# A change to a kernel

A Trainium2 kernel in Tile for eight cores. Each change is traced through the code before it is run; then its result is given, and at the end why.

## The inputs

From the reference program:

~~~python
D_MODEL = 1024
BATCH = 1
SEQ = 1024
DEPTH = 1
GRID_W = 64
CTX_LEN = 256
EPS = 1e-6
RG_WIDTH = D_MODEL
RG_BLOCKS = 16
RG_BLOCK = RG_WIDTH // RG_BLOCKS
RG_C = 8.0
CONV_W = 4
CONV_PAD_LEFT = 2
ML_WIDTH = D_MODEL
ML_HEADS = 4
ML_HEAD_DIM = ML_WIDTH // ML_HEADS
ML_QKV_BLOCK = 4
ML_CHUNK = 64
N_IN = 2 * RG_WIDTH + 2 * ML_WIDTH + 2 * D_MODEL
D_FF = int(math.ceil(8 * D_MODEL / 3 / 256)) * 256
kernel_name = "hybrid_rglru_mlstm_dit_block"
~~~

## The kernel

This version passes the check below. Parts that the changes do not touch are left out, as marked.

~~~python
from contextlib import ExitStack
import ml_dtypes
import numpy as np
import concourse.bass as bass
import concourse.tile as tile
from concourse import mybir
BF = mybir.dt.bfloat16
F32 = mybir.dt.float32
FR = mybir.dt.float32r
AF = mybir.ActivationFunctionType
ALU = mybir.AluOpType
AX = mybir.AxisListType
# ... lines 13 to 17 left out
NEG = -1.0e30
NJ = 11
D_FF = 2816
def input_shard_spec():
# ... lines 22 to 31 left out
        "ml_norm_g": (None, ALL),
        "ml_skip": (None, ALL),
# ... lines 34 to 41 stand in the diff
        f32[d, :, 0:128] = ok
        f32[d, 127 if d == 0 else 0, 128:256] = 1.0
        p = np.array([0, 1] + [2 + n for n in range(8)]) if d == 0 else np.array([1, 0] + [9 - n for n in range(8)])
        before = p[:, None] < p[None, :]
# ... lines 46 to 53 stand in the diff
    sb[:, 128:256] = 1.0
    sb[:, 256:288] = (i[:, None] // 4) == np.arange(32)[None, :]
    return f32.reshape(256, -1), b16.reshape(256, -1).astype(bf), idf, sb.astype(bf)
def kernel(tc, ins, outs):
    nc = tc.nc
    V, S, P, T, Y = nc.vector, nc.scalar, nc.gpsimd, nc.tensor, nc.sync
    pid = nc.partition_id()
    d = pid % 2
    par = (pid // 2) * 2 + (1 - d)
# ... lines 63 to 68 left out
    with es:
        ps = es.enter_context(tc.psum_pool(name="ps", bufs=8))
        K = es.enter_context(tc.sbuf_pool(name="keep", bufs=1))
        es.enter_context(tc.manual_schedule(engines={ET.PE, ET.Activation, ET.DVE, ET.Pool}))
        A = es.enter_context(tc.sbuf_pool(name="arena", bufs=1))
        def bank(dt=F32, shape=None):
            return ps.tile(shape or [128, 512], dt, name="bank", tag="bank")
        def at(kb, shape, dt, name, bufs=None):
            return A.tile(shape, dt, name=name, offset=int(kb * 1024), bufs=bufs)
        def exchange(dst, src, stream, **pat):
            with tc.collective(replica_groups=GROUP, shared_outs=[dst], sems=1, stream=stream) as cc:
                (r,) = cc.sems
                inc = cc.remote_dma_broadcast_einops(dst, src, remote_sem=r, **pat)
                cc.wait_inc(r, inc, acquire=[dst])
        hp = pid // 2
        cst = K.tile([128, 288], BF, name="cst")
        S.dma_start(out=cst[:], in_=t_cs[:, :])
        identb, onesb, bmask = cst[:, 0:128], cst[:, 128:256], cst[:, 256:288]
# ... lines 87 to 92 left out
        rgw = at(41, [128, 2, 2, 128], BF, "rgw")
        V.memset(rgw[:], 0.0)
        epsf = K.tile([128, 1], F32, name="epsf")
        V.memset(epsf[:], EPS)
        ss = K.tile([128, 3], F32, name="ss")
        V.memset(ss[:], 1.0)
        onesf = K.tile([128, 128], F32, name="onesf")
        V.memset(onesf[:], 1.0)
        S.dma_start(out=va[0:8, :], in_=ins["c"][0].rearrange("(k p) -> k p", p=128))
# ... lines 102 to 108 stand in the diff
        wmv = ins["w_mod"][0].rearrange("(k p) n -> p k n", p=128)
        Y.dma_start(out=wmA[:], in_=wmv[:, :, bass.ds(pid * 256, 256)])
        Y.dma_start(out=va[16:18, :], in_=ins["b_mod"][0, bass.ds(pid * 256, 256)].rearrange("(k p) -> k p", p=128))
        Y.dma_start(out=va[18:26, :], in_=ins["norm1_g"][0].rearrange("(k p) -> k p", p=128))
        xa = at(0, [128, 10, 1024], BF, "xa")
        win = ins["w_in"][0].rearrange("(k p) n -> p k n", p=128)
        w1 = at(28, [128, 8, 256], BF, "w1")
        identf = K.tile([128, 128], F32, name="identf")
        for s in range(10):
            if s == 2:
                Y.dma_start(out=identf[:], in_=t_ci[:, :])
            if s == 4:
                Y.dma_start(out=w1[:], in_=win[:, :, bass.ds(hp * 256 + 2048, 256)])
            Y.dma_start(out=xa[:, s, :], in_=xv[8 * s : 8 * s + 8, :, :] if s < 8 else ins["ctx"][0, 128 * (s - 8) : 128 * (s - 7), :])
        w1r = at(156.25, [128, 8, 128], BF, "w1r")
        Y.dma_start(out=w1r[:], in_=win[:, :, bass.ds(pid * 128, 128)])
        Y.dma_start(out=vb[19:21, :], in_=ins["rg_lambda"][0])
        for b in range(2):
            Y.dma_start(out=vb[4 + 4 * b : 8 + 4 * b, :], in_=ins["ml_conv_w"][0, :, bass.ds(hp * 256 + b * 128, 128)])
        Y.dma_start(out=vb[13:15, :], in_=ins["ml_conv_b"][0, bass.ds(hp * 256, 256)].rearrange("(b n) -> b n", b=2))
# ... lines 129 to 135 left out
        for q, nm in enumerate(("ml_wq", "ml_wk", "ml_wv")):
            Y.dma_start(out=w4[:, q], in_=ins[nm][0, bass.ds(hp * 64, 64)].rearrange("(b n) i o -> (n i) b o", b=2))
        wgt = K.tile([128, 2, 2, 3, 2, 4], BF, name="wgt")
        for g, nm in enumerate(("ml_wi", "ml_wf")):
            for q in range(2):
                for b in range(2):
                    Y.dma_start(
                        out=wgt[:, g, q, :, b],
                        in_=ins[nm][0, q].rearrange("(q r) h -> r q h", q=3)[bass.ds(hp * 256 + 128 * b, 128)],
                    )
        for g, nm in enumerate(("rg_wa", "rg_wx")):
            for b in range(2):
                Y.dma_start(
                    out=rgw[b * 64 : b * 64 + 64, :, g, b * 64 : b * 64 + 64],
                    in_=ins[nm][0, :, b].rearrange("d i o -> i d o"),
                )
# ... lines 152 to 160 stand in the diff
        Y.dma_start(out=va2[12:20, :], in_=ins["final_norm_g"][:].rearrange("(k p) -> k p", p=128))
        ub = at(136, [128, 2, 1288], FR, "ub")
        rb = at(188.5, [128, 1288], BF, "rb")
        z8 = K.tile([128, 8], F32, name="z8")
        P.memset(z8[:], 0.0)
        for t in (ub[:, 0], ub[:, 1], rb[:]):
            P.tensor_copy(t[:, 0:2], z8[:, 0:2])
            P.tensor_copy(t[:, 1026:1029], z8[:, 0:3])
            P.tensor_copy(t[:, 1285:1288], z8[:, 0:3])
        pv = bank(BF, [128, 128])
        T.transpose(pv[:], va[:], identb)
        junk = at(173.25, [128, 1024], BF, "junk")
        V.scalar_tensor_tensor(junk[:], x_t[:], 1.0, x_t[:], op0=ALU.mult, op1=ALU.mult, accum_out=ss[:, 0:1])
# ... lines 174 to 176 left out
        S.activation(sil[:].rearrange("p k c -> p c k"), vA[:, 0:16].rearrange("p (c k) -> p c k", c=2), AF.Silu)
        mmine = K.tile([128, 5], F32, name="mmine")
        rs = mmine[:, 4:5]
        S.activation(rs, ss[:, 0:1], AF.Sqrt, scale=1.0 / 1024, bias=epsf[:])
# ... lines 181 to 192 left out
        gat32 = at(48, [128, 8, 1280], FR, "gat32")
        gat = at(88, [128, 8, 1280], BF, "gat")
        def xtile(s):
            pt = bank(BF, [128, 8, 128])
            for k in range(8):
                T.transpose(pt[:, k, :], xa[:, s, k * 128 : k * 128 + 128], identb)
            (V.tensor_copy if s % 2 else S.copy)(gat32[:, :, 128 * s : 128 * s + 128], pt[:])
# ... lines 200 to 203 left out
        P.dma_start(out=wmB[:], in_=wmv[:, :, bass.ds(pid * 512 + 2048, 512)])
        w2 = at(108, [128, 8, 4, 128], BF, "w2")
# ... lines 206 to 212 left out
        g1n, g2n, gfn = vA[:, 18:26], vA[:, 36:44], vA[:, 44:52]
        s1 = K.tile([128, 8, 2], F32, name="s1")
        for c in range(2):
            V.scalar_tensor_tensor(s1[:, :, c], mv[:, 8:16, c], 1.0, g1n, op0=ALU.add, op1=ALU.mult)
        shb = K.tile([128, 8, 2], BF, name="shb")
        wl = at(116, [128, 8, 384], FR, "wl")
        wc = at(128, [128, 8, 256], FR, "wc")
        wcr = at(169.25, [128, 8, 128], FR, "wcr")
# ... lines 221 to 226 left out
        rsb = at(183.5, [128, 1280], F32, "rsb")
# ... lines 228 to 232 left out
        pb = bank()
# ... lines 234 to 236 left out
        bias = K.tile([128, 3, 2], F32, name="bias")
        V.tensor_copy(bias[:, 0:2], pb[:, 0:4].rearrange("p (j c) -> p j c", c=2))
        def gat_scale(eng, k):
            eng.tensor_tensor(gat[:, k, :], gat32[:, k, :], rsb[:], op=ALU.mult)
        def evac(o, hh):
            n = 256 if hh == 2 else 512
            t = at(191.25, [128, 512], F32, "ev", bufs=2)
            V.tensor_tensor(t[:, 0:n], o[:, 0:n], rsb[:, 512 * hh : 512 * hh + n], op=ALU.mult)
            return t[:, 0:n]
        def proj(b, hh):
            n = 256 if hh == 2 else 512
            o = bank()
            for k in range(8):
                w = wl[:, k, b * 128 : b * 128 + 128] if hh < 2 else wc[:, k, b * 128 : b * 128 + 128] if b < 2 else wcr[:, k, :]
                T.matmul(o[:, 0:n], w, gat32[:, k, 512 * hh : 512 * hh + n], start=(k == 0), stop=(k == 7))
            t = evac(o, hh)
            bi = bias[:, b, (1 if hh == 2 else 0) : (2 if hh == 2 else 1)]
            if hh == 2:
                dst = ub[:, b, 1029:1285] if b < 2 else rb[:, 1029:1285]
                S.activation(dst, t, AF.Identity, bias=bi)
            elif b < 2:
                S.activation(ub[:, b, 2 + 512 * hh : 2 + 512 * hh + 512], t, AF.Identity, bias=bi)
            else:
                dst = rb[:, 2:1026].rearrange("p (r c) -> p c r", c=64)[:, 32 * hh : 32 * hh + 32, :]
                S.activation(dst, t.rearrange("p (c r) -> p c r", r=16), AF.Identity, bias=bi)
        proj(0, 0)
        for s in range(6, 8):
# ... lines 264 to 324 stand in the diff
                        None,
# ... lines 326 to 355 stand in the diff
            if len(sent) > 1:
                tc.add_manual_dep(
# ... lines 358 to 360 left out
        def mat(kb, nm, name):
            t = at(kb, [128, 8, 1024], BF, name)
            for h in range(4):
# ... lines 364 to 370 stand in the diff
            for g in range(2):
                bulk(t[:, :, g, :], fsrc[:, :, g * D_FF + 256 * j : g * D_FF + 256 * j + 256])
            wfi[j] = t
        gofs = [8, 16, 24, 32, 40, 112]
        wfo = {}
        def ffn_out(j):
            n = 4 if j < 5 else 2
            t = at(gofs[j], [128, n, 1024], BF, f"wfo{j}")
            for a in range(0, n, 2):
                r0 = 512 * j + 128 * a
# ... lines 381 to 387 stand in the diff
            for j in range(4):
                T.matmul(o[:, 0:n], cdr[:, j, :] if i == 0 else cdm[:, i - 1, j, :], buf[:, base + j : base + j + n], start=(j == 0), stop=(j == 3))
# ... lines 390 to 413 stand in the diff
        gpm = K.tile([128, 8, 10, 2], F32, name="gpm")
# ... lines 415 to 430 stand in the diff
                T.matmul(pb2[:, 2 * b : 2 * b + 2], w2[:, k, b, :], shb[:, k, :], start=(k == 0), stop=(k == 7))
# ... lines 432 to 436 left out
        thr = [big[:, 0, :], big[:, 2, :]]
        thi = [big[:, 1, :], big[:, 3, :]]
# ... lines 439 to 450 stand in the diff
        xs = at(130.5, [128, 1024], BF, "xs")
        P.tensor_scalar(xs[:], xcb[:].rearrange("p b t -> p (b t)")[:, bass.ds(d * 1280 + 256, 1024)], ngh[:, 1:2], None, op0=ALU.mult)
        kw = at(178.4375, [128, 10, 256], BF, "kw")
        def do_qt(b, hh):
            o = bank()
            T.matmul(o[:], mqk[:, b, :], xc[:, b, 256 + 512 * hh : 768 + 512 * hh], start=True, stop=True)
            V.tensor_copy(qt[:, b, 512 * hh : 512 * hh + 512], o[:])
        def do_vx(cc):
# ... lines 459 to 467 stand in the diff
                c = 2 * cc + c2
# ... lines 469 to 495 stand in the diff
        fx = K.tile([128, 10], F32, name="fx")
# ... lines 497 to 504 stand in the diff
        S.activation(dum[:], epsf[:], AF.Exp)
        li = K.tile([128, 10], F32, name="li")
# ... lines 507 to 518 stand in the diff
        totb = K.tile([10, 128], F32, name="totb")
        V.tensor_copy(totb[:], o[0:10, 0:128])
        do_vx(0)
        o2 = bank()
        T.matmul(o2[:, 0:10], tri, lf[:], start=True, stop=False)
        T.matmul(o2[:, 0:10], totb[:], bef, start=False, stop=True)
        xrb = at(132.5, [128, 1280], BF, "xrb")
        for seg in (2, 0, 1):
            o, n = conv(rb[:], 0, seg)
            p0 = segpos[seg]
            S.activation(xrb[:, p0 : p0 + n], o[:, 0:n], AF.Identity, bias=rgcb)
        Bc = K.tile([128, 10], F32, name="Bc")
# ... lines 531 to 557 stand in the diff
        V.tensor_scalar(Mp[:], Mp[:], 0.0, None, op0=ALU.max)
        Mi = K.tile([128, 10], F32, name="Mi")
        V.tensor_tensor(Mi[:], Mp[:], Mend[:], op=ALU.max)
        Mt = K.tile([128, 10], F32, name="Mt")
        V.tensor_tensor(Mt[:], Mp[:], Ml[:], op=ALU.max)
        nMt = K.tile([128, 10], F32, name="nMt")
        V.tensor_scalar(nMt[:], Mt[:], -1.0, None, op0=ALU.mult)
        D = K.tile([128, 4, 10], F32, name="D")
        V.tensor_tensor(D[:, 1], Gc[:], Mi[:], op=ALU.subtract)
        V.tensor_tensor(D[:, 0], Mp[:], Mt[:], op=ALU.subtract)
# ... lines 568 to 587 stand in the diff
            for n in range(4):
                c = 2 + 4 * hh + n
                S.activation(W[:, 4 * hh + n, :], o[:, n * 128 : (n + 1) * 128], AF.Exp, bias=Gc[:, c : c + 1])
            sc = bank()
            for n in range(4):
                c = 4 * hh + n
                for b in range(2):
                    T.matmul(
                        sc[:, n * 128 : (n + 1) * 128],
                        xc[:, b, 256 + c * 128 : 256 + (c + 1) * 128],
                        qt[:, b, c * 128 : (c + 1) * 128],
# ... lines 599 to 637 stand in the diff
            Cp, Cn = Cs[(i + 1) % 2], Cs[i % 2]
            if i < 9:
                for b in range(2):
                    o = bank()
                    T.matmul(o[:, 0:257], kwf[:, bass.ds(n * 256 + b * 128, 128)], vxf[:, bass.ds(n * 257, 257)], start=True, stop=True)
                    if i == 0:
                        V.tensor_copy(Cn[:, b, :], o[:, 0:257])
                    else:
                        V.scalar_tensor_tensor(Cn[:, b, :], Cp[:, b, :], D[:, 3, bass.ds(n, 1)], o[:, 0:257], op0=ALU.mult, op1=ALU.add)
            if i >= 2:
                m = n - 2
                oi = bank()
                T.matmul(oi[:, 0:257], PTf[:, bass.ds(m * 128, 128)], vxf[:, bass.ds(n * 257, 257)], start=True, stop=False)
                for b in range(2):
                    T.matmul(oi[:, 0:257], qtb[:, b, bass.ds(m * 128, 128)], Cp[:, b, :], start=False, stop=(b == 1))
                dn = K.tile([128, 1], F32, name="dn", bufs=2)
                V.scalar_tensor_tensor(dn[:], oi[:, 256:257], -1.0, D[:, 2, bass.ds(n, 1)], op0=ALU.mult, op1=ALU.max)
                V.tensor_tensor(dn[:], dn[:], oi[:, 256:257], op=ALU.max)
                V.reciprocal(dn[:], dn[:])
# ... lines 657 to 684 stand in the diff
        V.scalar_tensor_tensor(s2[:], mvB[:, 16:24, 0], 1.0, g2n, op0=ALU.add, op1=ALU.mult)
# ... lines 686 to 696 stand in the diff
        ag = at(177.0, [128, 4, 2], F32, "ag")
# ... lines 698 to 702 left out
        S.activation(hr[:], ag[:, :, 1], AF.Sqrt, bias=epsf[:])
# ... lines 704 to 708 left out
        for h in range(2):
            o = bank(BF, [128, 4, 128])
            for m in range(4):
                mm = 4 * h + m
                T.transpose(o[:, m, :], hn[:, mm // 2, (mm % 2) * 128 : (mm % 2) * 128 + 128], identb)
            V.tensor_tensor(yml[:, 4 * h : 4 * h + 4, :], o[:], bal[:, 4 * h : 4 * h + 4, 0, :], op=ALU.mult)
            V.tensor_tensor(yml[:, 4 * h : 4 * h + 4, :], yml[:, 4 * h : 4 * h + 4, :], bal[:, 4 * h : 4 * h + 4, 1, :], op=ALU.add)
        mix = at(136.0, [128, 8, 128], BF, "mix")
        mrg = at(138.0, [128, 8, 128], F32, "mrg")
        for h in range(2):
            o = bank()
# ... lines 720 to 727 stand in the diff
            o = bank()
            for m in range(4):
                mm = 4 * h + m
# ... lines 731 to 737 stand in the diff
        x1 = at(154.25, [128, 8, 128], F32, "x1")
        sqb = at(158.25, [128, 8, 128], BF, "sqb")
        osum = bank()
        for mm in range(9):
            if mm < 8:
                h, m = divmod(mm, 4)
                if m == 0:
                    o = bank()
                for k in range(8):
                    T.matmul(o[:, m * 128 : (m + 1) * 128], wo[:, k, mm * 128 : (mm + 1) * 128], mix[:, k, :], start=(k == 0), stop=(k == 7))
                V.scalar_tensor_tensor(x1[:, mm, :], o[:, m * 128 : (m + 1) * 128], gate1h[:, mm : mm + 1], xT[:, mm, :], op0=ALU.mult, op1=ALU.add)
                S.activation(sqb[:, mm, :], x1[:, mm, :], AF.Square)
            if mm > 0:
                T.matmul(osum[:, 0:128], onesb, sqb[:, mm - 1, :], start=(mm == 1), stop=(mm == 8))
        ffn_out(3)
        ffn_out(4)
        r2 = at(176.25, [128, 128], F32, "r2")
        S.activation(r2[:], osum[:, 0:128], AF.Sqrt, scale=1.0 / 1024, bias=epsf[:])
        V.reciprocal(r2[:], r2[:])
        hT = at(160.25, [128, 8, 128], BF, "hT")
        for m in range(8):
            z = at(172.75, [128, 128], F32, "z", bufs=3)
            V.scalar_tensor_tensor(z[:], x1[:, m, :], s2[:, m : m + 1], r2[:], op0=ALU.mult, op1=ALU.mult)
            S.activation(hT[:, m, :], z[:], AF.Identity, bias=sh2[:, m : m + 1])
        S.activation(dum[:], epsf[:], AF.Silu)
        act = at(162.25, [128, 2 * NJ, 128], BF, "act")
        for j in range(NJ):
# ... lines 765 to 771 left out
            S.activation(sg[:], o[:, 0:256], AF.Silu)
            V.tensor_tensor(act[:, 2 * j : 2 * j + 2, :].rearrange("p a t -> p (a t)"), sg[:], o[:, 256:512], op=ALU.mult)
        for j in range(6):
            if j not in wfo:
                ffn_out(j)
        S.activation(dum[:], epsf[:], AF.Sqrt)
        x2 = at(168.75, [128, 8, 128], F32, "x2")
# ... lines 779 to 797 stand in the diff
        fin = at(174.25, [128, 1024], BF, "fin")
        V.tensor_scalar(fin[:, 0:512], oT[0][:].rearrange("p a t -> p (a t)"), r3[:], None, op0=ALU.mult)
        S.activation(fin[:, 512:1024], oT[1][:].rearrange("p a t -> p (a t)"), AF.Copy, scale=r3[:])
        oall = at(48, [128, 8, 1024], BF, "oall")
        exchange(oall[:], fin[:], "out", repeat="R p f -> S p R f")
# ... lines 803 to 805 left out
~~~

## The check

Each version is built for the chip and then run in the instruction-level simulator with its race detector on. The run must end, and the outputs must be finite and agree with the reference within bounds. A version can fail by a data race, a semaphore race, a deadlock, NaN or inf, wrong values, a read of memory that it has not written, or a refusal by the build. The simulator fills memory that was never written with NaN and refuses most reads of bytes that still belong to an earlier tile. Tile gives a tile its slot at its first write; tiles of one tag take their slots in the order in which the code first writes them, while other ready work may be reordered; a deadlock over slots is found when the kernel is built. The race detector takes semaphore waits and drains, with what follows from them, as order. Queue order serves between TensorE's matmuls and transposes, except in the row-tile case below; on another engine it does not order a compute instruction's write after an earlier compute instruction's read, whatever the distance. It also counts as data races, when nothing orders them, two engines on one PSUM bank and 32-partition quadrant, reads included; two matmuls from different row tiles of one tiling mode into one bank and quadrant; and two Pool instructions in which different Q7 cores both read or both write the same 16 partitions, the cores being counted from each operand's start partition. A wait on an engine's compute instruction covers its earlier compute instructions. Most reads of SBUF or PSUM bytes last written under another tensor's name are refused, padding included.

## Change 1, to the kernel above

~~~diff
--- before.py
+++ after.py
@@ -34,8 +34,8 @@
     }
 def _consts():
     bf = ml_dtypes.bfloat16
-    f32 = np.zeros((2, 128, 128 + 128 + 100 + 10), np.float32)
-    b16 = np.zeros((2, 128, 1024), np.float32)
+    f32 = np.zeros((2, 128, 128 + 128 + 100 + 10 + 2), np.float32)
+    b16 = np.zeros((2, 128, 512), np.float32)
     i = np.arange(128)
     for d in range(2):
         ok = (i[:, None] <= i[None, :]) if d == 0 else (i[:, None] >= i[None, :])
@@ -46,8 +46,8 @@
         f32[d, :, 256:356] = np.where(before.T, 0.0, NEG).reshape(1, 100)
         f32[d, :10, 356:366] = before
         mst = np.where(ok, 0.0, NEG)
-        b16[d, :, 0:512] = np.tile(mst.T, (1, 4))
-        b16[d, :, 512:1024] = np.tile(mst, (1, 4))
+        f32[d, :, 366 + (1 - d)] = NEG
+        b16[d, :, :] = np.tile(mst, (1, 4))
     idf = np.eye(128, dtype=np.float32)
     sb = np.zeros((128, 128 + 128 + 32), np.float32)
     sb[:, 0:128] = np.eye(128)
@@ -102,7 +102,7 @@
         S.dma_start(out=va[8:16, :], in_=ins["c_ctx"][:].rearrange("(k p) -> k p", p=128))
         dum = K.tile([128, 1], F32, name="dum")
         S.activation(dum[:], epsf[:], AF.Silu)
-        x_t = K.tile([128, 1024], BF, name="x_t")
+        x_t = at(175.25, [128, 1024], BF, "x_t")
         xv = ins["x"][0].rearrange("(r c) e -> c r e", c=64)
         Y.dma_start(out=x_t[:], in_=xv[bass.ds(pid * 8, 8), :, :])
         wmA = at(24, [128, 8, 256], BF, "wmA")
@@ -152,9 +152,9 @@
         gbias = K.tile([128, 2], BF, name="gbias")
         Y.dma_start(out=gbias[:, 0:1], in_=ins["ml_bi"][0, 0, :].partition_broadcast(128))
         Y.dma_start(out=gbias[:, 1:2], in_=ins["ml_bf"][0, 0, :].partition_broadcast(128))
-        dcf = at(44, [128, 366], F32, "dcf")
+        dcf = at(44, [128, 368], F32, "dcf")
         Y.dma_start(out=dcf[:], in_=t_cf[bass.ds(d * 128, 128), :])
-        dcb = at(46, [128, 1024], BF, "dcb")
+        dcb = at(46, [128, 512], BF, "dcb")
         Y.dma_start(out=dcb[:], in_=t_cb[bass.ds(d * 128, 128), :])
         Y.dma_start(out=va2[0:4, :], in_=ins["b_mod"][0, bass.ds(pid * 512 + 2048, 512)].rearrange("(k p) -> k p", p=128))
         Y.dma_start(out=va2[4:12, :], in_=ins["norm2_g"][0].rearrange("(k p) -> k p", p=128))
@@ -264,61 +264,34 @@
             xtile(s)
         proj(1, 0)
         for s in range(8, 10):
-            S.activation(junk[:], xa[:, s, :], AF.Square, accum_out=ss[:, s - 7 : s - 6])
+            xtile(s)
+        for k in range(8):
+            S.activation(wc[:, k], w1[:, k], AF.Copy, scale=s1[:, k, 1:2])
+        for s in range(8, 10):
+            V.scalar_tensor_tensor(junk[:], xa[:, s, :], 1.0, xa[:, s, :], op0=ALU.mult, op1=ALU.mult, accum_out=ss[:, s - 7 : s - 6])
         rsc = K.tile([128, 2], F32, name="rsc")
         S.activation(rsc[:], ss[:, 1:3], AF.Sqrt, scale=1.0 / 1024, bias=epsf[:])
         V.reciprocal(rsc[:], rsc[:])
-        for s in range(8, 10):
-            xtile(s)
-        o = bank()
-        for r_ in range(2):
-            T.matmul(o[:, r_ * 128 : (r_ + 1) * 128], rsc[:, r_ : r_ + 1].to_broadcast([128, 128]), identf[:], start=True, stop=True)
-        S.copy(rsb[:, 1024:1280], o[:, 0:256])
-        for k in range(8):
-            S.activation(wc[:, k], w1[:, k], AF.Copy, scale=s1[:, k, 1:2])
-        S.activation(dum[:], epsf[:], AF.Silu)
-        for k in range(5):
-            gat_scale(P, k)
         pvb = bank(BF, [128, 128])
         T.transpose(pvb[:], vb[:], identb)
         vB = K.tile([128, 128], F32, name="vB")
         V.tensor_copy(vB[:], pvb[:])
         rgcb, mlcb = vB[:, 12:13], vB[:, 13:15]
-        proj(0, 1)
-        cdr = at(36, [128, 4, 128], BF, "cdr")
-        cdm = at(32, [128, 2, 4, 128], FR, "cdm")
-        for b in range(2):
-            for j in range(4):
-                V.tensor_scalar(cdm[:, b, j, :], identb, vB[:, 4 + 4 * b + j : 5 + 4 * b + j], None, op0=ALU.mult)
-        proj(1, 1)
         bdn = at(37, [128, 3, 2, 32, 4], BF, "bdn")
         for q in range(3):
             for b in range(2):
-                V.tensor_tensor(
+                P.tensor_tensor(
                     bdn[:, q, b],
                     w4[:, q, b, :].unsqueeze(1).to_broadcast([128, 32, 4]),
                     bmask.unsqueeze(2).to_broadcast([128, 32, 4]),
                     op=ALU.mult,
                 )
         bd = [[bdn[:, q, b].rearrange("p n o -> p (n o)") for b in range(2)] for q in range(3)]
-        proj(0, 2)
-        pb = bank()
-        for k in range(8):
-            T.matmul(pb[:, 0:2], w1r[:, k, :], shb[:, k, :], start=(k == 0), stop=(k == 7))
-        V.tensor_copy(bias[:, 2], pb[:, 0:2])
-        for k in range(8):
-            V.tensor_scalar(wl[:, k, 256:384], w1r[:, k], s1[:, k, 0:1], None, op0=ALU.mult)
-        pbt = bank(BF, [128, 6, 128])
-        for q in range(3):
-            for b in range(2):
-                T.transpose(pbt[:, 2 * q + b, :], bd[q][b], identb)
-        bdt = at(38.5, [128, 6, 128], BF, "bdt")
-        V.tensor_copy(bdt[:], pbt[:])
         wgo = K.tile([128, 3, 2, 4, 2, 2], BF, name="wgo")
         for g in range(2):
             for b in range(2):
                 for q in range(3):
-                    V.tensor_scalar(
+                    P.tensor_scalar(
                         wgo[:, q, b, :, :, g],
                         wgt[:, g, :, q, b].rearrange("p d h -> p h d"),
                         1.0 / 32 if q == 1 else 0.5,
@@ -326,30 +299,55 @@
                         op0=ALU.mult,
                     )
         wgf = wgo[:].rearrange("p q b h d g -> p q b (h d g)")
+        cdr = at(36, [128, 4, 128], BF, "cdr")
+        for j in range(4):
+            P.tensor_scalar(cdr[:, j, :], identb, vB[:, j : j + 1], None, op0=ALU.mult)
+        xT = K.tile([128, 8, 128], BF, name="xT")
+        P.tensor_copy(xT[:], gat32[:, :, bass.ds(pid * 128, 128)])
+        proj(0, 1)
+        cdm = at(32, [128, 2, 4, 128], FR, "cdm")
+        for b in range(2):
+            for j in range(4):
+                V.tensor_scalar(cdm[:, b, j, :], identb, vB[:, 4 + 4 * b + j : 5 + 4 * b + j], None, op0=ALU.mult)
+        o = bank()
+        for r_ in range(2):
+            T.matmul(o[:, r_ * 128 : (r_ + 1) * 128], rsc[:, r_ : r_ + 1].to_broadcast([128, 128]), identf[:], start=True, stop=True)
+        S.copy(rsb[:, 1024:1280], o[:, 0:256])
+        for k in range(6):
+            gat_scale(P, k)
+        S.activation(dum[:], epsf[:], AF.Silu)
+        proj(0, 2)
+        pbt = bank(BF, [128, 6, 128])
+        for q in range(3):
+            for b in range(2):
+                T.transpose(pbt[:, 2 * q + b, :], bd[q][b], identb)
+        bdt = at(38.5, [128, 6, 128], BF, "bdt")
+        V.tensor_copy(bdt[:], pbt[:])
+        proj(1, 1)
+        pb = bank()
+        for k in range(8):
+            T.matmul(pb[:, 0:2], w1r[:, k, :], shb[:, k, :], start=(k == 0), stop=(k == 7))
+        V.tensor_copy(bias[:, 2], pb[:, 0:2])
+        for k in range(8):
+            V.tensor_scalar(wl[:, k, 256:384], w1r[:, k], s1[:, k, 0:1], None, op0=ALU.mult)
         proj(1, 2)
         pg = bank()
         for b in range(2):
             T.matmul(pg[:, 32 * b : 32 * b + 16], bdt[:, b, :], wgf[:, 0, b, :], start=True, stop=False)
             T.matmul(pg[:, 32 * b : 32 * b + 16], bdt[:, 2 + b, :], wgf[:, 1, b, :], start=False, stop=True)
             T.matmul(pg[:, 32 * b + 16 : 32 * b + 32], bdt[:, 4 + b, :], wgf[:, 2, b, :], start=True, stop=True)
-        gxu = K.tile([128, 64], FR, name="gxu")
+        gxu = K.tile([128, 64], BF, name="gxu")
         V.tensor_copy(gxu[:], pg[:, 0:64])
         pqk = bank()
         for b in range(2):
             T.matmul(pqk[:, b * 128 : (b + 1) * 128], bdt[:, b, :], bdt[:, 2 + b, :], start=True, stop=True)
         mqk = at(40, [128, 2, 128], FR, "mqk")
         V.tensor_scalar(mqk[:], pqk[:, 0:256].rearrange("p (b n) -> p b n", b=2), 1.0 / 16, None, op0=ALU.mult)
-        bdv = at(43, [128, 2, 128], FR, "bdv")
-        for b in range(2):
-            V.tensor_copy(bdv[:, b, :], bd[2][b])
-        for j in range(4):
-            V.tensor_scalar(cdr[:, j, :], identb, vB[:, j : j + 1], None, op0=ALU.mult)
-        gbf = K.tile([128, 2], F32, name="gbf")
-        V.tensor_copy(gbf[:], gbias[:])
-        hb = K.tile([128, 4], F32, name="hb")
-        V.tensor_scalar(hb[:], vB[:, 15:19], 0.5, None, op0=ALU.mult)
-        ngh = K.tile([128, 2], F32, name="ngh")
-        V.tensor_scalar(ngh[:], vB[:, 21:23], 0.5, None, op0=ALU.mult)
+        ubb = at(26, [128, 2, 1288], BF, "ubb")
+        V.tensor_copy(ubb[:, 0], ub[:, 0])
+        V.tensor_copy(ubb[:, 1], ub[:, 1])
+        for k in range(8):
+            V.tensor_scalar(wcr[:, k], w1r[:, k], s1[:, k, 1:2], None, op0=ALU.mult)
         sent = []
         def bulk(out, in_):
             t = Y.dma_start(out=out, in_=in_)
@@ -364,7 +362,7 @@
                 bulk(t[:, 2 * h : 2 * h + 2], ins[nm][0].rearrange("(k p) n -> p k n", p=128)[:, 2 * h : 2 * h + 2])
             return t
         fsrc = ins["w_ffn_in"][0].rearrange("(k p) n -> p k n", p=128)
-        fofs = [88, 96, 104, 48, 56, 64, 72, 80, 120, 128, 0]
+        fofs = [48, 56, 64, 72, 80, 88, 96, 104, 120, 128, 0]
         wfi = {}
         def ffn_in(j):
             t = at(fofs[j], [128, 8, 2, 256], BF, f"wfi{j}")
@@ -381,7 +379,6 @@
                 bulk(t[:, a : a + 2, :], ins["w_ffn_out"][0, r0 : r0 + 256, :].rearrange("(a p) n -> p a n", p=128))
             wfo[j] = t
         wbr = mat(0, "w_branch_rg", "wbr")
-        wbm = mat(16, "w_branch_ml", "wbm")
         def conv(buf, i, seg):
             o = bank()
             base, n = (1027, 256) if seg == 2 else (512 * seg, 512)
@@ -390,24 +387,26 @@
             return o, n
         segpos = {0: 256, 1: 768, 2: 0}
         xc = at(146.25, [128, 2, 1280], FR, "xc")
+        xcb = at(156.25, [128, 2, 1280], BF, "xcb")
         def mlconv(b):
             for seg in (2, 0, 1):
                 o, n = conv(ub[:, b], 1 + b, seg)
                 p0 = segpos[seg]
                 S.activation(xc[:, b, p0 : p0 + n], o[:, 0:n], AF.Silu, bias=mlcb[:, b : b + 1])
+        def upos(c):
+            return 1029 + 128 * c if c < 2 else 2 + 128 * (c - 2)
         def gate_half(part):
             pgt = bank()
             for c in range(10):
-                u0 = 1029 + 128 * c if c < 2 else 2 + 128 * (c - 2)
                 for b in range(2):
-                    src = xc[:, b, c * 128 : (c + 1) * 128] if part == 0 else ub[:, b, u0 : u0 + 128]
+                    src = xcb[:, b, c * 128 : (c + 1) * 128] if part == 0 else ubb[:, b, upos(c) : upos(c) + 128]
                     T.matmul(pgt[:, c * 16 : c * 16 + 16], src, gxu[:, 32 * b + 16 * part : 32 * b + 16 * part + 16], start=(b == 0), stop=(b == 1))
             return pgt[:, 0:160].rearrange("p (c s g) -> p s c g", s=8, g=2)
         mlconv(0)
         mlconv(1)
-        for k in range(8):
-            S.activation(wcr[:, k], w1r[:, k], AF.Copy, scale=s1[:, k, 1:2])
-        gat_scale(V, 6)
+        for b in range(2):
+            for p0, n in ((0, 256), (256, 512), (768, 512)):
+                V.tensor_copy(xcb[:, b, p0 : p0 + n], xc[:, b, p0 : p0 + n])
         gpu = K.tile([128, 8, 10, 2], F32, name="gpu")
         V.tensor_copy(gpu[:], gate_half(1))
         proj(2, 0)
@@ -415,16 +414,24 @@
         V.tensor_tensor(gpm[:], gate_half(0), gpu[:], op=ALU.add)
         gpa = K.tile([128, 8, 20], F32, name="gpa")
         exchange(gpa[:], gpm[:].rearrange("p s c g -> p s (c g)"), "gates", rearrange="R p S f -> S p R f")
-        xcb = at(156.25, [128, 2, 1280], BF, "xcb")
-        for b in range(2):
-            P.tensor_copy(xcb[:, b, :], xc[:, b, :])
-        gat_scale(P, 5)
+        hb = K.tile([128, 4], F32, name="hb")
+        V.tensor_scalar(hb[:], vB[:, 15:19], 0.5, None, op0=ALU.mult)
+        ngh = K.tile([128, 2], F32, name="ngh")
+        V.tensor_scalar(ngh[:], vB[:, 21:23], 0.5, None, op0=ALU.mult)
+        gbf = K.tile([128, 2], F32, name="gbf")
+        V.tensor_copy(gbf[:], gbias[:])
+        for k in (6, 7):
+            gat_scale(V, k)
+        S.activation(dum[:], epsf[:], AF.Exp)
+        kap = K.tile([128, 2], F32, name="kap")
+        S.activation(kap[:], vB[:, 19:21], AF.Exp, scale=-1.0)
         pvl = bank(BF, [128, 128])
         T.transpose(pvl[:], va2[:], identb)
         V.tensor_copy(vA[:, 32:52], pvl[:, 0:20])
         mmB = K.tile([128, 8], F32, name="mmB")
         mods(wmB, 4, mmB[:], 32)
-        w2s = w2
+        mallB = K.tile([128, 8, 8], F32, name="mallB")
+        exchange(mallB[:], mmB[:], "modsB", repeat="R p f -> S p R f")
         pb2 = bank()
         for b in range(4):
             for k in range(8):
@@ -439,12 +446,6 @@
         ta = [big[:, 4, :], big[:, 5, :]]
         aa = [big[:, 6, :], big[:, 7, :]]
         hdd = ta
-        def rg_tanh(dd):
-            for g in range(2):
-                for p0, n in ((0, 256), (256, 512), (768, 512)):
-                    o = bank()
-                    T.matmul(o[:, 0:n], rgw[:, dd, g, :], xrb[:, p0 : p0 + n], start=True, stop=True)
-                    S.activation((thr, thi)[g][dd][:, p0 : p0 + n], o[:, 0:n], AF.Tanh, scale=0.5, bias=hb[:, 2 * g + dd : 2 * g + dd + 1])
         qt = at(161.25, [128, 2, 1024], FR, "qt")
         vx = at(173.25, [128, 10, 257], BF, "vx")
         P.memset(vx[:, :, 256:257], 1.0)
@@ -459,9 +460,8 @@
             o = bank()
             for c2 in range(2):
                 c = 2 * cc + c2
-                u0 = 1029 + 128 * c if c < 2 else 2 + 128 * (c - 2)
                 for b in range(2):
-                    T.matmul(o[:, c2 * 256 + b * 128 : c2 * 256 + b * 128 + 128], ub[:, b, u0 : u0 + 128], bdv[:, b, :], start=True, stop=True)
+                    T.matmul(o[:, c2 * 256 + b * 128 : c2 * 256 + b * 128 + 128], ubb[:, b, upos(c) : upos(c) + 128], bd[2][b], start=True, stop=True)
             V.tensor_copy(vx[:, 2 * cc : 2 * cc + 2, 0:256], o[:].rearrange("p (c n) -> p c n", c=2))
             o = bank(BF, [128, 2, 2, 128])
             for c2 in range(2):
@@ -469,27 +469,50 @@
                 for b in range(2):
                     T.transpose(o[:, c2, b, :], xcb[:, b, c * 128 : (c + 1) * 128], identb)
             V.tensor_copy(kw[:, 2 * cc : 2 * cc + 2, :], o[:].rearrange("p c b n -> p c (b n)"))
+        def rg_tanh(dd):
+            for g in range(2):
+                for p0, n in ((0, 256), (256, 512), (768, 512)):
+                    o = bank()
+                    T.matmul(o[:, 0:n], rgw[:, dd, g, :], xrb[:, p0 : p0 + n], start=True, stop=True)
+                    S.activation((thr, thi)[g][dd][:, p0 : p0 + n], o[:, 0:n], AF.Tanh, scale=0.5, bias=hb[:, 2 * g + dd : 2 * g + dd + 1])
+            V.scalar_tensor_tensor(thi[dd], thi[dd], 1.0, xrb[:], op0=ALU.add, op1=ALU.mult)
+        def rg1(dd):
+            S.activation(ta[dd], thr[dd], AF.Tanh, scale=kap[:, dd : dd + 1], bias=kap[:, dd : dd + 1])
+            S.activation(aa[dd], thr[dd], AF.Exp, scale=nkap[:, dd : dd + 1], bias=nkap[:, dd : dd + 1])
+            S.activation(thr[dd], thr[dd], AF.Exp, scale=nkap2[:, dd : dd + 1], bias=nkap2[:, dd : dd + 1])
+            V.scalar_tensor_tensor(thr[dd], thr[dd], 1.0, ta[dd], op0=ALU.add, op1=ALU.mult)
+        def rg2(dd):
+            S.activation(ta[dd], thr[dd], AF.Sqrt, scale=0.25)
+            P.tensor_tensor(thi[dd], thi[dd], ta[dd], op=ALU.mult)
+        def rg3(dd):
+            hd, a_, b_ = hdd[dd], aa[dd], thi[dd]
+            if dd == 0:
+                V.tensor_tensor_scan(hd, a_, b_, 0.0, op0=ALU.mult, op1=ALU.add)
+            else:
+                V.tensor_tensor_scan(hd[:, 255::-1], a_[:, 255::-1], b_[:, 255::-1], 0.0, op0=ALU.mult, op1=ALU.add)
+                V.tensor_tensor_scan(hd[:, 1279:255:-1], a_[:, 1279:255:-1], b_[:, 1279:255:-1], hd[:, 0:1], op0=ALU.mult, op1=ALU.add)
         for b in range(2):
             for hh in range(2):
                 do_qt(b, hh)
-        proj(2, 1)
-        bun = at(136, [128, 8, 5, 128], BF, "bun")
-        SLOT = (4, 0, 2, 3)
+        bun = at(136, [128, 8, 3, 128], BF, "bun")
+        bun2 = at(142, [128, 8, 2, 128], BF, "bun2")
+        DST = ((bun, 2), (bun, 0), (bun2, 0), (bun2, 1))
+        w2s = w2
         def lat_proj(b, hh):
             o = bank()
             for k in range(8):
                 T.matmul(o[:], w2s[:, k, b, :], gat[:, k, 512 * hh : 512 * hh + 512], start=(k == 0), stop=(k == 7))
+            t, q = DST[b]
             S.activation(
-                bun[:, 4 * hh : 4 * hh + 4, SLOT[b], :],
+                t[:, 4 * hh : 4 * hh + 4, q, :],
                 o[:].rearrange("p (s t) -> p s t", s=4),
                 AF.Tanh if b else AF.Gelu_apprx_tanh,
                 scale=0.5 if b else 1.0,
                 bias=halfb[:, b : b + 1] if b else bias2[:, 0:1],
             )
-        tri, eend = dcf[:, 0:128], dcf[:, 128:256]
+        tri = dcf[:, 0:128]
         pbm = dcf[:, 256:356].rearrange("p (a b) -> p a b", a=10)
         bef = dcf[0:10, 356:366]
-        S.activation(dum[:], epsf[:], AF.Exp)
         gs = K.tile([128, 20], F32, name="gs")
         V.tensor_reduce(gs[:], gpa[:].rearrange("p r f -> p f r"), axis=AX.X, op=ALU.add)
         gv = gs[:].rearrange("p (c g) -> p c g", g=2)
@@ -497,8 +520,6 @@
         V.tensor_scalar(fx[:], gv[:, :, 1], gbf[:, 1:2], None, op0=ALU.add)
         sp = K.tile([128, 10], F32, name="sp")
         V.scalar_tensor_tensor(sp[:], fx[:], -1.0, fx[:], op0=ALU.mult, op1=ALU.max)
-        kap = K.tile([128, 2], F32, name="kap")
-        S.activation(kap[:], vB[:, 19:21], AF.Exp, scale=-1.0)
         S.activation(sp[:], sp[:], AF.Exp, scale=-1.0)
         S.activation(sp[:], sp[:], AF.Ln, bias=1.0)
         S.activation(kap[:], kap[:], AF.Ln, bias=1.0)
@@ -507,12 +528,14 @@
         V.tensor_scalar(li[:], gv[:, :, 0], gbf[:, 0:1], None, op0=ALU.add)
         for k in range(8):
             V.tensor_scalar(w2s[:, k], w2[:, k], s1[:, k, 0:1], None, op0=ALU.mult)
-        gat_scale(V, 7)
+        proj(2, 1)
         proj(2, 2)
         lf = K.tile([128, 10], F32, name="lf")
         V.scalar_tensor_tensor(lf[:], fx[:], 0.0, sp[:], op0=ALU.min, op1=ALU.subtract)
         nkap = K.tile([128, 2], F32, name="nkap")
         V.tensor_scalar(nkap[:], kap[:], -4.0, None, op0=ALU.mult)
+        nkap2 = K.tile([128, 2], F32, name="nkap2")
+        V.tensor_scalar(nkap2[:], kap[:], -8.0, None, op0=ALU.mult)
         V.tensor_scalar(kap[:], kap[:], 4.0, None, op0=ALU.mult)
         o = bank()
         T.matmul(o[0:10, 0:128], lf[:], onesf[:], start=True, stop=True)
@@ -531,27 +554,27 @@
         V.tensor_copy(Bc[:], o2[:, 0:10])
         Gc = K.tile([128, 10], F32, name="Gc")
         V.tensor_tensor(Gc[:], li[:], Bc[:], op=ALU.subtract)
+        o = bank()
+        T.transpose(o[0:10, 0:128], Gc[:], identf[:])
         do_vx(1)
-        rg_tanh(0)
+        Gr = at(191.25, [10, 3, 128], F32, "Gr")
+        zr = at(192.75, [10, 128], F32, "zr")
+        P.memset(zr[:], 0.0)
+        V.tensor_copy(Gr[:, 0, :], o[0:10, 0:128])
+        gmx = K.tile([10, 1], F32, name="gmx")
+        V.tensor_reduce(gmx[:], Gr[:, 0, :], axis=AX.X, op=ALU.max)
+        V.tensor_tensor_scan(Gr[:, 1, :], zr[:], Gr[:, 0, :], NEG, op0=ALU.add, op1=ALU.max)
+        V.tensor_tensor_scan(Gr[:, 2, ::-1], zr[:], Gr[:, 0, ::-1], NEG, op0=ALU.add, op1=ALU.max)
+        V.tensor_scalar(Gr[:, 1, :], Gr[:, 1, :], dcf[0:10, 366:367], None, op0=ALU.add)
+        V.scalar_tensor_tensor(Gr[:, 1, :], Gr[:, 2, :], dcf[0:10, 367:368], Gr[:, 1, :], op0=ALU.add, op1=ALU.max)
+        om = bank()
+        T.matmul(om[:, 16:26], gmx[:].to_broadcast([10, 128]), identf[0:10, 0:10], start=True, stop=True)
+        T.transpose(om[:, 0:10], Gr[:, 1, :], identf[0:10, 0:10])
         Ml = K.tile([128, 10], F32, name="Ml")
-        for g0, g1 in ((0, 4), (4, 8), (8, 10)):
-            n = g1 - g0
-            o = bank()
-            T.matmul(o[:, 0 : n * 128], identb, dcb[:, 0 : n * 128], start=True, stop=False)
-            for c in range(g0, g1):
-                T.matmul(
-                    o[:, (c - g0) * 128 : (c - g0 + 1) * 128], Gc[:, c : c + 1].to_broadcast([128, 128]), identf[:], start=False, stop=(c == g1 - 1)
-                )
-            V.tensor_reduce(Ml[:, g0:g1], o[:, 0 : n * 128].rearrange("p (c s) -> p c s", s=128), axis=AX.X, op=ALU.max)
-        do_vx(2)
-        rg_tanh(1)
-        o = bank()
-        T.matmul(o[:, 0:10], eend, Ml[:], start=True, stop=True)
-        do_vx(3)
-        do_vx(4)
         Mend = K.tile([128, 10], F32, name="Mend")
-        V.tensor_copy(Mend[:], o[:, 0:10])
-        mx = K.tile([128, 10, 10], F32, name="mx")
+        V.tensor_copy(Mend[:], om[:, 16:26])
+        V.tensor_copy(Ml[:], om[:, 0:10])
+        mx = at(193.25, [128, 10, 10], F32, "mx")
         V.tensor_tensor(mx[:], pbm, Mend[:].unsqueeze(1).to_broadcast([128, 10, 10]), op=ALU.add)
         Mp = K.tile([128, 10], F32, name="Mp")
         V.tensor_reduce(Mp[:], mx[:], axis=AX.X, op=ALU.max)
@@ -568,20 +591,15 @@
         V.tensor_tensor(D[:, 2], nMt[:], Bc[:], op=ALU.subtract)
         V.tensor_tensor(D[:, 3], Mp[:], Mi[:], op=ALU.subtract)
         S.activation(D[:], D[:], AF.Exp)
-        def rg1(dd):
-            S.activation(ta[dd], thr[dd], AF.Tanh, scale=kap[:, dd : dd + 1], bias=kap[:, dd : dd + 1])
-            S.activation(aa[dd], thr[dd], AF.Exp, scale=nkap[:, dd : dd + 1], bias=nkap[:, dd : dd + 1])
-            P.tensor_tensor(thr[dd], aa[dd], aa[dd], op=ALU.mult)
-        rg1(0)
-        lat_proj(1, 0)
-        for c in (0, 1, 2, 9, 3, 8, 4, 7, 5, 6):
-            V.tensor_scalar(kw[:, c, :], kw[:, c, :], D[:, 1, c : c + 1], None, op0=ALU.mult)
+        rg_tanh(0)
+        for cc in (2, 3, 4):
+            do_vx(cc)
         qtb = at(169.25, [128, 2, 1024], BF, "qtb")
         W = at(124, [128, 8, 128], BF, "W")
         PT = W
-        for hh in range(2):
-            o = bank()
-            T.matmul(o[:], identb, dcb[:, 512:1024], start=True, stop=False)
+        def weights_half(hh):
+            o = bank()
+            T.matmul(o[:], identb, dcb[:], start=True, stop=False)
             for n in range(4):
                 c = 2 + 4 * hh + n
                 T.matmul(o[:, n * 128 : (n + 1) * 128], nMt[:, c : c + 1].to_broadcast([128, 128]), identf[:], start=False, stop=(n == 3))
@@ -599,39 +617,32 @@
                         start=(b == 0),
                         stop=(b == 1),
                     )
-            V.tensor_tensor(PT[:, 4 * hh : 4 * hh + 4, :].rearrange("p n t -> p (n t)"), sc[:], W[:, 4 * hh : 4 * hh + 4, :].rearrange("p n t -> p (n t)"), op=ALU.mult)
             o = bank()
             for n in range(4):
                 T.matmul(o[:, n * 128 : (n + 1) * 128], D[:, 0, 2 + 4 * hh + n : 3 + 4 * hh + n].to_broadcast([128, 128]), identf[:], start=True, stop=True)
             for b in range(2):
                 V.tensor_tensor(qtb[:, b, 512 * hh : 512 * hh + 512], qt[:, b, 512 * hh : 512 * hh + 512], o[:], op=ALU.mult)
+            V.tensor_tensor(PT[:, 4 * hh : 4 * hh + 4, :].rearrange("p n t -> p (n t)"), sc[:], W[:, 4 * hh : 4 * hh + 4, :].rearrange("p n t -> p (n t)"), op=ALU.mult)
+        for c in (0, 1, 2, 9, 3, 8, 4, 7, 5, 6):
+            V.tensor_scalar(kw[:, c, :], kw[:, c, :], D[:, 1, c : c + 1], None, op0=ALU.mult)
+        weights_half(0)
+        rg_tanh(1)
+        weights_half(1)
+        rg1(0)
         rg1(1)
-        lat_proj(1, 1)
-        for dd in range(2):
-            V.scalar_tensor_tensor(thi[dd], thi[dd], 1.0, xrb[:], op0=ALU.add, op1=ALU.mult)
+        lat_proj(1, 0)
         hO = at(120, [128, 8 * 256], BF, "hO")
         Cs = [at(126 + 1.0625 * i, [128, 2, 257], BF, f"C{i}") for i in range(2)]
         kwf = kw[:].rearrange("p c n -> p (c n)")
         vxf = vx[:].rearrange("p c n -> p (c n)")
         PTf = PT[:].rearrange("p c n -> p (c n)")
-        def rg2(dd):
-            V.scalar_tensor_tensor(thr[dd], thr[dd], 1.0, ta[dd], op0=ALU.add, op1=ALU.mult)
-            S.activation(ta[dd], thr[dd], AF.Sqrt, scale=0.25)
-            P.tensor_tensor(thi[dd], thi[dd], ta[dd], op=ALU.mult)
-        def rg3(dd):
-            hd, a_, b_ = hdd[dd], aa[dd], thi[dd]
-            if dd == 0:
-                V.tensor_tensor_scan(hd, a_, b_, 0.0, op0=ALU.mult, op1=ALU.add)
-            else:
-                V.tensor_tensor_scan(hd[:, 255::-1], a_[:, 255::-1], b_[:, 255::-1], 0.0, op0=ALU.mult, op1=ALU.add)
-                V.tensor_tensor_scan(hd[:, 1279:255:-1], a_[:, 1279:255:-1], b_[:, 1279:255:-1], hd[:, 0:1], op0=ALU.mult, op1=ALU.add)
         extra = {
-            0: lambda: (lat_proj(2, 0), rg2(0)),
-            1: lambda: lat_proj(2, 1),
-            2: lambda: (lat_proj(3, 0), rg2(1)),
-            3: lambda: lat_proj(3, 1),
-            5: lambda: (lat_proj(0, 0), rg3(0)),
-            7: lambda: (lat_proj(0, 1), rg3(1)),
+            1: lambda: lat_proj(1, 1),
+            2: lambda: rg2(0),
+            3: lambda: lat_proj(0, 0),
+            5: lambda: (lat_proj(0, 1), rg3(0)),
+            6: lambda: rg2(1),
+            8: lambda: rg3(1),
         }
         for i in range(10):
             n = i + d * (1 - 2 * i) if i < 2 else i + d * (11 - 2 * i)
@@ -657,28 +668,31 @@
                 S.activation(hO[:, bass.ds(m * 256, 256)], oi[:, 0:256], AF.Copy, scale=dn[:])
             if i in extra:
                 extra[i]()
-        for j in range(3):
-            ffn_in(j)
-        ffn_out(5)
+        wbm = mat(16, "w_branch_ml", "wbm")
         wo = mat(32, "w_out", "wo")
-        mallB = K.tile([128, 8, 8], F32, name="mallB")
-        exchange(mallB[:], mmB[:], "modsB", repeat="R p f -> S p R f")
-        H = at(116, [128, 8, 256], BF, "H")
-        exchange(H[:], hO[:].rearrange("p (s f) -> p s f", s=8), "h", rearrange="R p S f -> S p R f")
-        V.tensor_tensor(hdd[0][:, 256:1280], hdd[0][:, 256:1280], hdd[1][:, 256:1280], op=ALU.add)
-        V.tensor_tensor(
-            bun[:, :, 4, :].rearrange("p s (c r) -> p s c r", r=16),
-            hdd[0][:, 256:1280].rearrange("p (r s c) -> p s c r", s=8, c=8),
-            bun[:, :, 4, :].rearrange("p s (c r) -> p s c r", r=16),
-            op=ALU.mult,
-        )
         V.scalar_tensor_tensor(
             bun[:, :, 1, :], bun[:, :, 0, :], 1.0, xs[:].rearrange("p (s t) -> p s t", s=8), op0=ALU.add, op1=ALU.mult
         )
         V.tensor_scalar(bun[:, :, 0, :], bun[:, :, 0, :], 1.0, ngh[:, 0:1], op0=ALU.add, op1=ALU.mult)
-        bal = at(183.5, [128, 8, 5, 128], BF, "bal")
+        V.tensor_tensor(hdd[0][:, 256:1280], hdd[0][:, 256:1280], hdd[1][:, 256:1280], op=ALU.add)
+        V.tensor_tensor(
+            bun[:, :, 2, :].rearrange("p s (c r) -> p s c r", r=16),
+            hdd[0][:, 256:1280].rearrange("p (r s c) -> p s c r", s=8, c=8),
+            bun[:, :, 2, :].rearrange("p s (c r) -> p s c r", r=16),
+            op=ALU.mult,
+        )
+        H = at(116, [128, 8, 256], BF, "H")
+        exchange(H[:], hO[:].rearrange("p (s f) -> p s f", s=8), "h", rearrange="R p S f -> S p R f")
+        bal = at(183.5, [128, 8, 3, 128], BF, "bal")
         exchange(bal[:].rearrange("p r a t -> p r (a t)"), bun[:].rearrange("p s a t -> p s (a t)"), "bundle", rearrange="R p S f -> S p R f")
-        for j in range(3, 10):
+        for g in range(2):
+            for hh in range(2):
+                lat_proj(2 + g, hh)
+        bal2 = at(189.5, [128, 8, 2, 128], BF, "bal2")
+        exchange(bal2[:].rearrange("p r a t -> p r (a t)"), bun2[:].rearrange("p s a t -> p s (a t)"), "bundle2", rearrange="R p S f -> S p R f")
+        for j in range(8):
+            ffn_in(j)
+        for j in range(8, 10):
             ffn_in(j)
         mvB = mallB[:].rearrange("p r (i c) -> p (r i) c", c=2)
         s2 = K.tile([128, 8], F32, name="s2")
@@ -686,11 +700,6 @@
         gate1h = K.tile([128, 8], F32, name="gate1h")
         V.tensor_scalar(gate1h[:], mvB[:, 0:8, 0], 0.5, None, op0=ALU.mult)
         sh2, gate2 = mvB[:, 8:16, 0], mvB[:, 24:32, 0]
-        px = bank(BF, [128, 8, 128])
-        xT = at(181.5, [128, 8, 128], BF, "xT")
-        for k in range(8):
-            T.transpose(px[:, k, :], x_t[:, k * 128 : (k + 1) * 128], identb)
-        V.tensor_copy(xT[:], px[:])
         hsum = at(146.25, [128, 4, 2, 128], F32, "hsum")
         V.tensor_tensor(hsum[:].rearrange("p h a n -> p h (a n)"), H[:, 0::2, :], H[:, 1::2, :], op=ALU.add)
         st = at(176.75, [128, 4, 6], F32, "st")
@@ -720,8 +729,8 @@
             for m in range(4):
                 mm = 4 * h + m
                 for k in range(8):
-                    T.matmul(o[:, m * 128 : (m + 1) * 128], wbr[:, k, mm * 128 : (mm + 1) * 128], bal[:, k, 4, :], start=(k == 0), stop=(k == 7))
-            V.scalar_tensor_tensor(mrg[:, 4 * h : 4 * h + 4, :], bal[:, 4 * h : 4 * h + 4, 2, :], 1.0, o[:].rearrange("p (m t) -> p m t", m=4), op0=ALU.add, op1=ALU.mult)
+                    T.matmul(o[:, m * 128 : (m + 1) * 128], wbr[:, k, mm * 128 : (mm + 1) * 128], bal[:, k, 2, :], start=(k == 0), stop=(k == 7))
+            V.scalar_tensor_tensor(mrg[:, 4 * h : 4 * h + 4, :], bal2[:, 4 * h : 4 * h + 4, 0, :], 1.0, o[:].rearrange("p (m t) -> p m t", m=4), op0=ALU.add, op1=ALU.mult)
         ffn_in(10)
         ffn_out(0)
         for h in range(2):
@@ -731,7 +740,7 @@
                 for k in range(8):
                     T.matmul(o[:, m * 128 : (m + 1) * 128], wbm[:, k, mm * 128 : (mm + 1) * 128], yml[:, k, :], start=(k == 0), stop=(k == 7))
             mml = at(142.0, [128, 4, 128], F32, "mml", bufs=2)
-            V.scalar_tensor_tensor(mml[:], bal[:, 4 * h : 4 * h + 4, 3, :], 1.0, o[:].rearrange("p (m t) -> p m t", m=4), op0=ALU.add, op1=ALU.mult)
+            V.scalar_tensor_tensor(mml[:], bal2[:, 4 * h : 4 * h + 4, 1, :], 1.0, o[:].rearrange("p (m t) -> p m t", m=4), op0=ALU.add, op1=ALU.mult)
             V.tensor_tensor(mix[:, 4 * h : 4 * h + 4, :], mml[:], mrg[:, 4 * h : 4 * h + 4, :], op=ALU.add)
         ffn_out(1)
         ffn_out(2)
@@ -779,19 +788,27 @@
         osum2 = bank()
         oT = [bank(F32, [128, 4, 128]) for _ in range(2)]
         xg = at(64, [128, 8, 128], F32, "xg")
-        for mm in range(9):
-            if mm < 8:
+        o2 = [bank(), bank()]
+        zb = at(174.25, [128, 512], BF, "zb")
+        P.memset(zb[:], 0.0)
+        for h in range(2):
+            T.matmul(o2[h][:], identb, zb[:], start=True, stop=False)
+        for j in range(6):
+            for mm in range(8):
                 h, m = divmod(mm, 4)
-                if m == 0:
-                    o = bank()
-                for j in range(2 * NJ):
-                    T.matmul(o[:, m * 128 : (m + 1) * 128], wfo[j // 4][:, j % 4, mm * 128 : (mm + 1) * 128], act[:, j, :], start=(j == 0), stop=(j == 2 * NJ - 1))
-                V.scalar_tensor_tensor(x2[:, mm, :], o[:, m * 128 : (m + 1) * 128], gate2[:, mm : mm + 1], x1[:, mm, :], op0=ALU.mult, op1=ALU.add)
-                S.activation(sqb[:, mm, :], x2[:, mm, :], AF.Square)
-                V.tensor_scalar(xg[:, mm, :], x2[:, mm, :], gfn[:, mm : mm + 1], None, op0=ALU.mult)
-            if mm > 0:
-                T.matmul(osum2[:, 0:1], sqb[:, mm - 1, :], onesb[:, 0:1], start=(mm == 1), stop=(mm == 8))
-                T.transpose(oT[(mm - 1) // 4][:, (mm - 1) % 4, :], xg[:, mm - 1, :], identf[:])
+                for a in range(4 if j < 5 else 2):
+                    jj = 4 * j + a
+                    T.matmul(
+                        o2[h][:, m * 128 : (m + 1) * 128], wfo[j][:, a, mm * 128 : (mm + 1) * 128], act[:, jj, :], start=False, stop=(jj == 2 * NJ - 1 and m == 3)
+                    )
+                if j == 5 and m == 3:
+                    for mq in range(4 * h, 4 * h + 4):
+                        V.scalar_tensor_tensor(x2[:, mq, :], o2[h][:, (mq % 4) * 128 : (mq % 4 + 1) * 128], gate2[:, mq : mq + 1], x1[:, mq, :], op0=ALU.mult, op1=ALU.add)
+                        S.activation(sqb[:, mq, :], x2[:, mq, :], AF.Square)
+                        V.tensor_scalar(xg[:, mq, :], x2[:, mq, :], gfn[:, mq : mq + 1], None, op0=ALU.mult)
+        for mm in range(8):
+            T.matmul(osum2[:, 0:1], sqb[:, mm, :], onesb[:, 0:1], start=(mm == 0), stop=(mm == 7))
+            T.transpose(oT[mm // 4][:, mm % 4, :], xg[:, mm, :], identf[:])
         r3 = at(177.5, [128, 1], F32, "r3")
         S.activation(r3[:], osum2[:, 0:1], AF.Sqrt, scale=1.0 / 1024, bias=epsf[:])
         V.reciprocal(r3[:], r3[:])
~~~

### Trace

1. Hunks in order.
 - `_consts`: f32 rows 366→368, b16 rows 1024→512.
 - `x_t` moves from `keep` to arena 175.25; `dcf` and `dcb` resized.
 - Projection prologue reordered: `bdn`, `wgo`, `cdr` on Pool; `xT` into `keep` from `gat32`; context squares on DVE.
 - `gxu` to BF, `bdv` dropped, new `ubb` at 26, `wcr` on DVE.
 - `fofs` permuted; `wbm` issued later; `xcb` earlier and on DVE; `gate_half` reads BF.
 - `modsB` exchange earlier; `kap`, `hb`, `ngh`, `gbf` moved.
 - `do_vx` uses `ubb` and `bd[2]`; the rg helpers are rewritten; `bun` splits into `bun`/`bun2`.
 - `nkap2`; running maxima by scans (`Gr`, `zr`, `gmx`, `om`); `mx` to arena.
 - `weights_half`, the `extra` schedule, the tail exchanges, `bal2`.
 - `px` removed; final matmul accumulates in `o2[0..1]` seeded by `zb`.

2. Constants. `f32[d, :, 366 + (1 - d)] = NEG`: d=0 sets column 367, d=1 column 366. Row width 128+128+100+10+2 = 368, as in `dcf`. `b16` keeps `np.tile(mst, (1, 4))`, the old 512:1024 half, and `weights_half` reads `dcb[:]`, 512 wide. The declarations of `t_cf` and `t_cb` are not printed.

3. `x_t`: 2048 bytes, 175.25 to 177.25. `junk` is 173.25 to 175.25, so `scalar_tensor_tensor(junk[:], x_t[:], ...)` does not overwrite its input. Later `vx` (173.25 to 178.27) waits for both. `keep` loses `x_t` and `mx`, gains an `xT` of 2048 bytes: no growth of note.

4. Does `xT` hold the right tokens? `x_t` was `xv[pid*8 ..+8]`; `xa[:, s]` for s<8 is `xv[8s..]`. Hence `gat32[:, :, pid*128 ..]` is the transpose of that tile. All ten `xtile` calls precede it. Pool reads and writes SBUF, start partition 0.

5. Prologue. `vB` is written before `cdr` reads `vB[:, j:j+1]`. `bdn` is complete before `pbt`, `wgo` before `pg`. `rsb[:, 1024:1280]` is written before `gat_scale(P, k)` reads all 1280 columns and before `proj(0, 2)`. `wc` is scaled ahead of `proj(0, 2)`; `wl[:, k, 256:384]` ahead of `proj(2, 0)`; `bias[:, 2]` likewise. `gat_scale` covers 0–5 on Pool and 6, 7 on DVE: all eight.

6. `ubb` spans 26 KiB plus 5152 bytes, to 31.03. Is each byte written in `ub`? Pads 0:2, 1026:1029, 1285:1288 by Pool; 2:514 and 514:1026 by `proj(b,0)`, `proj(b,1)`; 1029:1285 by `proj(b,2)`. `proj(1, 2)` comes before the copies, so the whole 1288 columns exist. `w1` (28–32) was last read for `wc` and in earlier bias work. `wbm` at 16–32 would land on `ubb`; it is now issued after the loop, past the last `do_vx`.

7. `xcb` at 156.25 overlaps `w1r` (156.25–158.25). The reads of `w1r` (`pb`, `wl`, `wcr`) all come earlier in program order. `gate_half` pairs BF `xcb`/`ubb` with BF `gxu`; `do_vx` pairs BF with BF `bd[2][b]`, whose `bdn` at 37–38.5 lives until `wo`, issued after the loop. The rounding of gate inputs costs some accuracy, about bf16 size per term.

8. Scans. Old `Ml[t]` was max over s≤t (d=0) or s≥t (d=1) of `Gc[s]`. `T.transpose(o[0:10, 0:128], Gc[:], identf[:])` gives [10,128]. Scan state: (0 + state) max G, from NEG: a prefix maximum; the reversed one a suffix maximum. d=0: `Gr1 + 0`, then max with `Gr2 - 1e30` leaves the prefix. d=1: prefix − 1e30, then max with `Gr2 + 0` leaves the suffix. All finite. Old `Mend` was `Ml` at row 127 or 0, which is the whole maximum, `gmx`. The broadcast matmul gives out[m,n] = gmx[n]. `om[:, 16:26]` is complete before the transpose clears bits in the bank; as the Trainium skill states under PSUM, `first_mm` clears bits and not data, so the values stay.

9. Space for these: `Gr` 191.25–192.75, `zr` to 193.25, `mx` 193.25 plus 400 bytes. `ev` (191.25–195.25) is last used in `proj(2, 2)`, which precedes them. Operands start at partition 0, pointer scalars included.

10. RG path. `nkap2` is made from `kap` before `kap` is scaled by 4, so exp(-8κ(thr+1)) is the square of `aa`. In `rg1`, `ta` and `aa` read `thr` before it is overwritten. `thi` gets (thi+1)·xrb in `rg_tanh`, and `xrb` is done by then. `rg2(0)` at i=2, `rg3(0)` at 5, `rg2(1)` at 6, `rg3(1)` at 8: each chain in order. If `big` shares `gat32`'s bytes (its line is left out), its first write in `rg_tanh(0)` follows `proj(2, 2)`.

11. Chunk part. `do_vx` 0, 1 and then 2, 3, 4 precede the `kw` scaling. `weights_half` is the old body with `qtb` moved up; `qtb` at 169.25 follows the last use of `wcr`. Loop i=0 writes Cn, i=2 reads m=n−2, i=9 only reads out; unchanged.

12. Bundles. `DST` puts lat 0 in slot 2 and lat 1 in slot 0, lat 2 and 3 in `bun2`. The readers use `bal` 0, 1, 2 and `bal2` 0, 1 correspondingly. `bun` 136–142, `bun2` 142–146, over the `ub` already released. `bal` 183.5–189.5 and `bal2` to 193.5 are disjoint. Could `ffn_in` overwrite `gat` or `w2` before the late `lat_proj(2..3)`? All `ffn_in` calls follow in program order, so their writes depend on those reads.

13. Exchanges: every core runs the same order, and no exchange needs a result of a later one. Whether a further stream name has a limit is not printed.

14. Final accumulation. `zb` 174.25–175.25 is zeroed by Pool, then `T.matmul(o2[h][:], identb, zb[:], start=True, stop=False)` sets all 512 columns to 0. Trips: j=0 gives jj 0–3; j=3 gives 12–15; j=5 gives 20, 21. Every later matmul has `start=False`, so it adds; nothing else starts a group in those banks. DVE reads `o2[0]` at j=5, mm=3, when its last write has been issued; TensorE then writes only `o2[1]`, another bank. Live banks: 2 + `osum2` + 2 `oT` = 5 of 8. `wfo[5]` is issued by the `if j not in wfo` loop.

15. `xg` (64–68) and `oall` (48–64) now overlie other `wfi` tiles, all read before them. `gate1h`, `s2` still read `mallB`, now filled earlier.

16. No fault found in the printed lines. The riskiest new access is the `ubb` copy and its region under `wbm`; the later `wbm = mat(16, ...)` and `proj(1, 2)` before the copies close it. Remaining risk: bf16 gates against the bounds, and unprinted tile offsets. Forecast: it passes.

Verdict before the run: it passes the check (chance of passing: 70 in 100).

### Result

The version passed the check.

## Why change 1 passed

A near version deadlocked:

~~~text
concourse.bass_interp.DeadlockException: Deadlock detected!
Tile wbm_1278 (needed by I-1279, InstDMACopy from kernel.py::351) is waiting for a slot of tag 'offset=16384 bytes=16384 bufs=1 align_bytes=32' of pool 'arena' (bufs=1); live tiles on the bytes of that tag's free slots: ubb_576.
Tile xcb_585 (needed by I-622, InstTensorCopy from kernel.py::407) is waiting for a slot of tag 'offset=160000 bytes=5120 bufs=1 align_bytes=32' of pool 'arena' (bufs=1); live tiles on the bytes of that tag's free slots: w1r_153.
If tiles on the same bytes must be live at the same time, give one of them other bytes, for example with offset= or a larger ring window.
[cut]
~~~

From that version to this one (the hunks that bear on the fault; 6 others are left out):

~~~diff
--- before.py
+++ after.py
@@ -347,4 +347,6 @@
         V.tensor_copy(ubb[:, 0], ub[:, 0])
         V.tensor_copy(ubb[:, 1], ub[:, 1])
+        for k in range(8):
+            V.tensor_scalar(wcr[:, k], w1r[:, k], s1[:, k, 1:2], None, op0=ALU.mult)
         sent = []
         def bulk(out, in_):
@@ -406,7 +408,4 @@
             for p0, n in ((0, 256), (256, 512), (768, 512)):
                 V.tensor_copy(xcb[:, b, p0 : p0 + n], xc[:, b, p0 : p0 + n])
-                if b == 0 and p0 == 768:
-                    for k in range(8):
-                        V.tensor_scalar(wcr[:, k], w1r[:, k], s1[:, k, 1:2], None, op0=ALU.mult)
         gpu = K.tile([128, 8, 10, 2], F32, name="gpu")
         V.tensor_copy(gpu[:], gate_half(1))
~~~

The fragile place is `xcb = at(156.25, ...)`, whose first 2,048 of 5,120 bytes are those of `w1r`. Tile gives `xcb` its slot at its first write, and that write needs every `w1r` reader to be finished.

DVE stands in `manual_schedule`, so its instructions keep code order. In this version `V.tensor_scalar(wcr[:, k], w1r[:, k], ...)` stands after the `ubb` copies, ahead of `mlconv` and of the first `V.tensor_copy(xcb[...])`. The other printed `w1r` readers, `pb` and `wl`, come earlier still. The slot becomes free.

In the near version the same `wcr` loop sat under `if b == 0 and p0 == 768`, behind the first `xcb` copies on the same engine. The first copy waited for `w1r`, and the last `w1r` reads waited behind that copy. The message names exactly this: `xcb_585`, needed by I-622, waits while `w1r_153` is live. The first line, `wbm_1278` held by `ubb_576`, is likely a consequence. `ubb` is still read by `do_vx`, whose matmuls stand on TensorE behind `gate_half(0)`, which reads `xcb`, and here `wbm` is issued after those reads.

The deciding rule, a slot at first write with DVE kept in order, comes from the checker's stated behaviour, the code and the message.

On a chip. No chip run of this version is shown, and a pass in the simulator leaves that open.

The trace in hindsight. Step 7 decided it: it saw that `xcb` shares bytes with `w1r` and put the `pb`, `wl` and `wcr` reads before it. Step 6 closed the `ubb` and `wbm` pair that the message also lists. Step 16 ranked that second pair as the riskiest, although the near version's cycle ran through `w1r`. 

Steps 2, 10 and 13 leaned on lines not printed: the `t_cf` and `t_cb` declarations, the placement of `big`, and any limit on stream names. Part of step 4's `xtile` count is also unprinted. The pass settles, for the simulator, the doubts about BF gate inputs against the bounds and the extra stream name.

To carry over. When a tile's first write moves earlier or to another engine in a manually scheduled kernel with fixed offsets, list every reader of the tile whose bytes it reuses and check that none stands behind that write on the same in-order engine.
